# A change to a kernel

A Trainium2 kernel in raw Bass. Each change is traced through the code before it is run; then its result is given, and at the end why.

## The inputs

From the reference program:

~~~python
D_MODEL = 1024
BATCH = 1
SEQ = 512
DEPTH = 1
N_META = 16
SSM_WIDTH = D_MODEL // 2
SSM_GROUP = 16
SSM_GROUPS = SSM_WIDTH // SSM_GROUP
SSM_STATE = 64
MLSTM_WIDTH = D_MODEL // 2
MLSTM_HEADS = 4
MLSTM_HEAD_DIM = MLSTM_WIDTH // MLSTM_HEADS
MLSTM_CHUNK = 64
QK_CONV = 4
FFN_DIM = 2816
FFN_CONV = 3
NORM_EPS = 1e-6
PAD_LOG_INPUT_GATE = -1e4
IN_WIDTHS = (SSM_WIDTH, MLSTM_WIDTH, MLSTM_WIDTH, MLSTM_WIDTH, MLSTM_WIDTH, MLSTM_HEADS, MLSTM_HEADS, D_MODEL, D_MODEL)
IN_SPLITS = tuple(int(s) for s in np.cumsum(IN_WIDTHS)[:-1])
N_IN = int(sum(IN_WIDTHS))
HEAD_DIM = 64
N_HEADS = D_MODEL // HEAD_DIM
N_MOBA = N_HEADS // 4
N_FOX = (N_HEADS - N_MOBA) // 2
N_DIL = N_HEADS - N_MOBA - N_FOX
N_ALIBI = N_MOBA + N_DIL
MOBA_BLOCK = 256
MOBA_TOPK = 3
MOBA_QCHUNK = 32
FOX_QBLOCK = 128
DIL_PAIRS = ((128, 1), (512, 4), (2048, 16))
DIL_BLOCK = 128
D_FF = 4 * D_MODEL
QKV_COLS = 3 * D_MODEL
FOX_GATE_COLS = N_FOX * HEAD_DIM
W_MOBA = N_MOBA * HEAD_DIM
EPS = 1e-6
def setup_inputs(seed=0):
    out = dict(first_inputs(seed))
    for name, value in second_inputs(seed + 1).items():
        if name != "x":
            out[name + "_2"] = value
    return out
def setup_inputs(seed=0):
    import zlib
    import numpy as np
    out = dict(_drawn_inputs(seed))
    spreads = {}
    factors = {'g_mix_post': 3.292,
     'ssm_lambda_re': 8.0,
     'b_qk_conv': 4.444,
     'g_head_norm': 3.896,
     'g_ffn_pre': 3.214,
     'g_ffn_post': 4.757,
     'b_ffn_conv': 4.746,
     'attn_norm_2': 5.109,
     'b_forget_2': 3.489,
     'q_gain_2': 8.0,
     'k_gain_2': 8.0,
     'out_gain_2': 6.346,
     'mlp_norm_2': 4.356}
    for name, (base, spread) in spreads.items():
        noise = np.random.default_rng([zlib.crc32(name.encode()), seed]).standard_normal(out[name].shape)
        drawn = base * np.exp(spread * noise) if base else spread * noise
        out[name] = __import__('jax').numpy.asarray(drawn.astype(out[name].dtype))
    for name, factor in factors.items():
        out[name] = (out[name] * factor).astype(out[name].dtype)
    return out
~~~

## The kernel

This version passes the check below. Parts that the changes do not touch are left out, as marked.

~~~python
import math
from contextlib import contextmanager
import concourse.bass as bass
import numpy as np
from concourse import mybir
P = 128
D_MODEL = 1024
KT = D_MODEL // P
# ... lines 9 to 14 stand in the diff
STEP = 4
CHUNKS = T1 // STEP
SEG = CHUNKS // 2
# ... lines 18 to 20 left out
N_MOBA, N_FOX = 4, 6
# ... lines 22 to 27 left out
FOX_TILES = (2, 3, 4)
# ... lines 29 to 37 left out
U_U, U_GATES, U_Q, U_K, U_V, U_O, U_GA = 0, 4, 5, 9, 13, 17, 21
U_GLU = U_GA + 16
U_MERGE = U_GLU + 2
U_OUT = U_MERGE + KT
# ... lines 42 to 69 left out
        self.eng, self.steps, self.n, self.shift, self.last = eng, steps, {}, {}, None
# ... lines 71 to 75 left out
    def do(self, ins, sem=None):
        sem = sem or self.steps
        ins.then_inc(sem, 1)
        self.n[sem.name] = self.n.get(sem.name, 0) + 1
        self.last = (sem, self.value(sem))
# ... lines 81 to 85 left out
        before = dict(self.n)
# ... lines 87 to 91 left out
        for sem, k in per_trip.items():
# ... lines 93 to 100 left out
def build(nc, w_units, x_t, cols_in, consts_in, sel_in, ssm_b_in, ssm_c_in, alibi_in, dil_in, out):
# ... lines 102 to 104 left out
    def fixed(name, shape, dt=fp32):
# ... lines 106 to 109 left out
        at = place[0]
        place[0] += size
        return at
    def at(name, shape, where, dt=fp32):
# ... lines 114 to 119 left out
    hhi = fixed("h_hi", [KT, T1], f32r)
    hlo = fixed("h_lo", [KT, T1], f32r)
    Z2 = region(tile528)
    sq = [fixed(f"sq{j}", [T1]) for j in range(2)]
    acc = fixed("acc", [T1])
    rs = fixed("rs", [T1])
# ... lines 126 to 129 left out
    small = fixed("small", [500])
# ... lines 131 to 133 left out
    R = region(16 * T1 * 4 + 3 * 4 * T1 * 4)
# ... lines 135 to 144 left out
    ybhi = at("yb_hi", [HEADS1, T1], Z2, f32r)
    yblo = at("yb_lo", [HEADS1, T1], Z2 + 4 * T1 * 4, f32r)
    ysum = at("y_sum", [KT, T1], Z2)
    u = at("u", [CT, 4, CHUNKS], Zu)
    ya = at("y_a", [CT, T1], Zu)
    Wm = at("w_mlstm", [1360], Zu)
    num = at("num", [T1], Zu + 5440)
# ... lines 152 to 164 left out
    G = at("gates", [2 * KT, T1], R)
    og = at("o_gate", [HEADS1, T1], R + 16 * T1 * 4)
    yahi = at("ya_hi", [CT, T1], R + 20 * T1 * 4, f32r)
    yalo = at("ya_lo", [CT, T1], R + 24 * T1 * 4, f32r)
    fahi = at("ffn_hi", [KT, SEQ], R, f32r)
    falo = at("ffn_lo", [KT, SEQ], R + 16384, f32r)
    gp = [at(f"gate_pad{j}", [T1 + 2], R + 32768 + 2144 * j) for j in range(2)]
    cg = [at(f"gate_conv{j}", [SEQ], R + 37056 + 2048 * j) for j in range(2)]
    tup = [at(f"up{j}", [SEQ], R + 41152 + 2048 * j) for j in range(2)]
# ... lines 174 to 191 left out
    identr = at("ident_r", [P], Zv, f32r)
    maskr = at("mask_qk_r", [P], Zv + 512, f32r)
    dilr = at("dil_mask_r", [2, SEQ], Zv + 1024, f32r)
# ... lines 195 to 200 left out
    PS = nc.alloc_psum_tensor("ps", [P, 8, 512], fp32)
    sems = {}
    def sem(name):
        if name not in sems:
            sems[name] = nc.alloc_semaphore(name)
        return sems[name]
    raw_in = [sem(f"raw_in{j}") for j in range(RING)]
    hi_ready, lo_ready = sem("hi_ready"), sem("lo_ready")
    unit_done, evacuated = sem("unit_done"), sem("evacuated")
# ... lines 210 to 212 left out
    def sm(name):
        j = PAIRS * SLOTS.index("ni" if name == "ai" else name)
        return small[:, j:j + PAIRS]
    r2c = small[:, 0:20]
    esel = small[:, 300:300 + KT]
    nm, rsum, rinv = (small[:, 32 + 8 * j:40 + 8 * j] for j in range(3))
    gms, gy, gtmp = (small[:, 64 + 16 * j:76 + 16 * j] for j in range(3))
    def col(name, j=0, n=1, p0=0, p1=P):
# ... lines 221 to 226 stand in the diff
        return t.bitcast(fp32)
    def c_at(j):
# ... lines 229 to 231 left out
    QB = [(0, 0), (2, 0), (0, 128), (1, 0)]
    T_ORDER = (1, 3, 0, 2)
    block = nc.Block()
    with block as block:
# ... lines 236 to 263 left out
        def _(act):
# ... lines 265 to 274 left out
            def squares(norm, src, first_wait):
                for m in range(KT):
                    first_wait(m)
                    if m == 0:
                        act.wait_ge(sem("rs_ready"), norm)
                        A.do(dn.activation(acc[:, 0:src(0).shape[-1]], src(0), ACT.Square), sem("sq_ready"))
                    else:
                        if m >= 3:
                            act.wait_ge(sem("sq_added"), 6 * POST.index(norm) + m - 2)
                        A.do(dn.activation(sq[m % 2][:, 0:src(m).shape[-1]], src(m), ACT.Square), sem("sq_ready"))
            def tile_square(norm, m, src):
                if m == 0 and norm:
                    act.wait_ge(sem("rs_ready"), norm)
                if m >= 2:
                    act.wait_ge(sem("tile_summed"), (KT - 1) * PRE.index(norm) + m - 1)
                A.do(dn.activation(sq[m % 2][:, 0:src.shape[-1]], src, ACT.Square), sem("tile_sq"))
            def rsqrt(norm, n):
                act.wait_ge(sem("ms_ready"), norm + 1)
                A.do(dn.activation(acc[:, 0:n], rs[:, 0:n], ACT.Abs_reciprocal_sqrt), sem("rsqrt_ready"))
# ... lines 294 to 341 left out
            def conv_taps(m):
# ... lines 343 to 350 left out
                for k in range(1, 4):
                    if k == 3:
                        act.wait_ge(sem("tap_added"), 3 * m + 1)
                    A.do(dn.activation(sq[k % 2][:, 0:T1 - k], src[:, 0:T1 - k], ACT.Identity,
                                       scale=col("w_qk", 8 * (3 - k) + m)), sem("tap_ready"))
# ... lines 356 to 377 left out
            def mlstm_num(h):
                act.wait_ge(sem("nd_mm"), h + 1)
                if h:
                    act.wait_ge(sem("yb_lo"), h)
                A.do(dn.activation(two(acc[:, :]), PS[:, 6:8, 0:HALF], ACT.Square), sem("densq_ready"))
                A.do(dn.activation(two(num[:, :]), PS[:, 4:6, 0:HALF], ACT.Copy))
                A.do(dn.activation(two(sq[0][:, :]), PS[:, 4:6, 0:HALF], ACT.Square), sem("numsq_ready"))
            def mlstm_out(h):
# ... lines 386 to 392 stand in the diff
                    rsqrt(0, T1)
# ... lines 394 to 428 left out
                if n == K_AFTER:
                    act.wait_ge(sem("k_mm"), 1)
                    A.do(dn.activation(kst[:, :, :], PS[:, 4, :].rearrange("p (a b) -> p a b", a=CT), ACT.Copy), sem("k_out"))
                    act.wait_ge(sem("kz"), 1)
                    A.fence()
                    for s in range(STEP):
                        for g in range(4):
                            k = 32 * (STEP - s)
                            A.do(dn.activation(kblk[32 * s:32 * s + 32, :, g, 32 * s:P], kst[32 * g:32 * g + 32, :, 0:k],
                                               ACT.Copy), sem("k_ready") if g == 3 else None)
# ... lines 439 to 444 left out
                if n in VT_AFTER:
# ... lines 446 to 448 left out
                    A.do(dn.activation(vs[:, 0:4, P * j:P * j + P], PS[:, 6, :].rearrange("p (a b) -> p a b", a=4), ACT.Copy))
                    A.do(dn.activation(vs[0:16, 4, P * j:P * j + P], PS[0:16, 7, 0:P], ACT.Copy), sem("vs_ready"))
# ... lines 451 to 457 stand in the diff
                        A.do(dn.activation(yahi[:, j, :], ya[:, j, :], ACT.Copy), sem("ya_hi"))
                if n >= U_GA - 1:
# ... lines 460 to 466 stand in the diff
                split_hi(n + LOOK)
# ... lines 468 to 498 stand in the diff
                A.do(dn.activation(dst, tup[f % 2][:, :], ACT.Copy), sem("fa_hi"))
# ... lines 500 to 506 stand in the diff
                act.wait_ge(sem("conv2_ready"), rf + (f + 1))
# ... lines 508 to 565 left out
            def exps(i, hh):
# ... lines 567 to 570 left out
                for t in T_ORDER:
                    act.wait_ge(sem("max_ready"), 4 * h + BANK_DONE[t])
                    bank, c = QB[t]
# ... lines 574 to 584 left out
                act.wait_ge(sem("attn_done"), b // HD)
# ... lines 586 to 610 left out
            A.do(dn.activation(kbr[:, :], kbias[:, :], ACT.Copy), sem("bias_hi"))
            split_hi(gate_unit(1) + LOOK)
            split_hi(gate_unit(2) + LOOK)
            for j in range(3):
                act.wait_ge(evacuated, gate_unit(j) + 1)
                A.do(dn.activation(sgf[:, j, :], sgf[:, j, :], ACT.Sigmoid), sem("sgf_ready"))
            for i in range(1, KT):
                last = i == KT - 1
# ... lines 619 to 625 left out
                if last:
                    moba_gain(1)
                split_hi(qk_unit(i, 0) + LOOK)
                if i == KT - 3:
# ... lines 630 to 635 stand in the diff
                if i == KT - 2:
# ... lines 637 to 643 left out
            qk_rsqrt(KT - 1, 1)
# ... lines 645 to 650 stand in the diff
            split_hi(U_OA + 5)
# ... lines 652 to 659 left out
            for j in range(KB):
                act.wait_ge(sem("yt_mm"), KA + j + 1)
                A.do(dn.activation(ydhi[:, j, :], PS[:, 2 + j, :], ACT.Identity, scale=col("out_gain", KA + j)), sem("y2_hi"))
            for m in range(KT):
# ... lines 664 to 668 left out
                A.do(dn.activation(hhi[:, m, 0:SEQ], x[:, m, META:T1], ACT.Identity, scale=col("mlp_norm", m)), sem("h4_hi"))
                A.do(dn.activation(sqm[m][:, :], x[:, m, META:T1], ACT.Square), sem("tile_sq"))
# ... lines 671 to 697 left out
        def _(dve):
            Dv = Order(dve, dve_steps)
            v = nc.vector
            M, A_, S_ = ALU.mult, ALU.add, ALU.subtract
# ... lines 702 to 708 left out
            def tt(o, a, b, op, s=None):
                Dv.do(v.tensor_tensor(o, a, b, op), s)
            def ts(o, a, s1, s2, op0, op1=None, s=None):
                if op1 is None:
                    Dv.do(v.tensor_scalar(o, a, s1, None, op0), s)
                else:
                    Dv.do(v.tensor_scalar(o, a, s1, s2, op0, op1), s)
# ... lines 716 to 723 stand in the diff
                dve.wait_ge(sem("rsqrt_ready"), norm + 1)
                newton(rs[:, 0:n], acc[:, 0:n], sq[0][:, 0:n], rs[:, 0:n], sem("rs_ready"))
                Dv.fence()
            def newton(ms, y, tmp, dst, s=None):
                stt(tmp, y, -0.5, y, M, M)
# ... lines 729 to 736 left out
            Dv.do(v.memset(small[:, 490:491], EPS), sem("eps_set"))
# ... lines 738 to 855 left out
            def rotate(t, sg, back):
# ... lines 857 to 859 left out
                c0 = sg * SEG
# ... lines 861 to 897 left out
            def mlstm_probs(h):
# ... lines 899 to 902 left out
                for j, (bank, c) in {1: (5, 0), 2: (4, 0), 3: (4, 272), 4: (4, 416)}.items():
                    k = min(P, S_LEN[j])
                    w = Wm[0:k, S_OFF[j]:S_OFF[j] + S_LEN[j]]
                    stt(w, PS[0:k, bank, c:c + S_LEN[j]], sc, w, M, M, sem("p_ready") if j == 4 else None)
            def mlstm_den(h):
                dve.wait_ge(sem("densq_ready"), h + 1)
                Dv.fence()
                tt(acc[:, :], acc[:, :], sq[1][:, :], ALU.max, sem("den_used"))
                Dv.fence()
                ts(acc[:, :], acc[:, :], EPS, 1e-36, M, A_)
            def mlstm_out(h):
                dve.wait_ge(sem("ss_mm"), h + 1)
                Dv.fence()
                stt(two(acc[:, :]), PS[:, 4:6, 0:HALF], 1.0 / P, two(acc[:, :]), M, A_, sem("z_ready"))
                dve.wait_ge(sem("sd_ready"), h + 1)
                newton(acc[:, :], sq[1][:, :], sq[0][:, :], acc[:, :])
                Dv.fence()
                dve.wait_ge(sem("numsq_ready"), h + 1)
# ... lines 921 to 929 stand in the diff
                    rstd(0, T1)
# ... lines 931 to 934 left out
                if n == Y_AFTER[-1] + 1:
                    for j in range(CT):
                        dve.wait_ge(sem("ya_hi"), j + 1)
                        tt(yalo[:, j, :], ya[:, j, :], f32(yahi[:, j, :]), S_, sem("ya_lo"))
# ... lines 939 to 950 left out
                elif n < U_V:
                    if n == U_K:
                        dve.wait_ge(sem("c_ready"), STEP + 1)
                    tt(two(qk[:, n - U_Q, :]), pair(s), two(rs[:, :]), M, evacuated)
                elif n < U_O:
# ... lines 956 to 958 left out
                    if j == 3:
# ... lines 960 to 968 stand in the diff
                    discretise_1()
# ... lines 970 to 983 left out
                if n >= U_GA - 1:
                    h, k = divmod(n - (U_GA - 1), 4)
                    if h < HEADS1:
                        (lambda h: None, mlstm_probs, mlstm_den, mlstm_out)[k](h)
# ... lines 988 to 1006 stand in the diff
                    s = (U_MERGE + j) % 2
# ... lines 1008 to 1027 stand in the diff
                    if m < KT:
                        tt(ysum[:, m, 0:n], ysum[:, m, 0:n], rs[:, 0:n], M)
                    if m:
                        dve.wait_ge(sem(hi), m)
                        stt(hlo[:, m - 1, 0:n], x[:, m - 1, c0:T1], col(pre, m - 1), f32(hhi[:, m - 1, 0:n]), M, S_, sem(lo))
                    if m < KT:
# ... lines 1034 to 1042 stand in the diff
                tt(tup[f % 2][:, :], tup[f % 2][:, :], cg[f % 2][:, :], M, sem("fa_pre"))
            def ffn_lo(f, rf, fl, rfl):
                dve.wait_ge(sem("fa_hi"), rf + (f + 1))
                pick = (slice(None), slice(fl, fl + 1) if isinstance(rfl, int) else bass.ds(rfl + fl, 1), slice(None))
                tt(falo[pick].rearrange("p a b -> p (a b)"), tup[f % 2][:, :],
                   f32(fahi[pick].rearrange("p a b -> p (a b)")), S_, sem("fa_lo"))
            def ffn_pair(s, r, f, rf, fl, rfl):
# ... lines 1050 to 1060 stand in the diff
                if fl:
                    ffn_lo(f - 1, rf, fl - 1, rfl)
# ... lines 1063 to 1069 stand in the diff
                    ffn_pair(s0 + 2 * q, 0, f0 + q, 0, q, 0)
                with Dv.loop(tiles // 2 - 1, {lo_ready: 4, evacuated: 4, sem("fa_pre"): 2, sem("fa_lo"): 2}) as i:
# ... lines 1072 to 1125 left out
            def qk_norm(i, w):
                dve.wait_ge(sem("qrs_ready"), 2 * i + w + 1)
                Dv.fence()
                newton(sq[w][:, 0:SEQ], (acc, rows)[w][:, 0:SEQ], qtmp[:, :], sq[w][:, 0:SEQ])
                Dv.fence()
                if i >= 2:
                    dve.wait_ge(sem("qk_mm"), 2 * (i - 1))
                stt((qa, ka)[w][i % 2][:, :], qr[w][:, :], col(("q_gain", "k_gain")[w], i), sq[w][:, 0:SEQ], M, M,
                    sem("aug_ready"))
# ... lines 1135 to 1157 left out
                   rinv[:, 4 * hh:4 * hh + 4].unsqueeze(2).to_broadcast([P, 4, HD]), M, sem("attn_done"))
# ... lines 1159 to 1169 left out
            def fox_gate(m):
# ... lines 1171 to 1173 left out
                bank = qk_unit(0, 0 if m == FOX_TILES[-1] else 1) % 2
# ... lines 1175 to 1179 left out
            def out_part(m):
                n = U_OA + m
                dve.wait_ge(unit_done, n + 1)
                tt(x[:, m, META:T1], x[:, m, META:T1], PS[:, n % 2, :], A_, evacuated)
# ... lines 1184 to 1199 left out
            for i in range(1, KT):
                last = i == KT - 1
# ... lines 1202 to 1220 left out
                qk_ms(i, 0)
                split_lo(qk_unit(i, 1) + LOOK)
# ... lines 1223 to 1229 stand in the diff
            qk_ms(KT - 1, 1)
# ... lines 1231 to 1264 stand in the diff
            for j in range(KB):
                dve.wait_ge(sem("y2_hi"), KA + j + 1)
                stt(ydlo[:, j, :], PS[:, 2 + j, :], col("out_gain", KA + j), f32(ydhi[:, j, :]), M, S_, sem("y2_lo"))
            def h4_lo(m):
                dve.wait_ge(sem("h4_hi"), m + 1)
                stt(hlo[:, m, 0:SEQ], x[:, m, META:T1], col("mlp_norm", m), f32(hhi[:, m, 0:SEQ]), M, S_, sem("h4_lo"))
            for j in range(KT // 2):
# ... lines 1272 to 1274 left out
                for o in range(2):
                    m = 2 * j + o
                    tt(x[:, m, META:T1], x[:, m, META:T1], PS[:, OB_BANK[n % 2] + o, :], A_, evacuated if o else sem("x3_even"))
# ... lines 1278 to 1324 left out
        def _(pool):
# ... lines 1326 to 1328 left out
            M, A_, S_ = ALU.mult, ALU.add, ALU.subtract
            def tt(o, a, b, op, s=None):
                Po.do(g.tensor_tensor(o, a, b, op), s)
            def post_norm(norm, n):
                for m in range(1, KT - 1):
                    pool.wait_ge(sem("sq_ready"), KT * POST.index(norm) + m + 1)
                    Po.fence()
                    tt(acc[:, 0:n], acc[:, 0:n], sq[m % 2][:, 0:n], A_, sem("sq_added"))
# ... lines 1337 to 1362 left out
            for j in range(STEP):
# ... lines 1364 to 1375 left out
                tt(dn_, t3[2], t3[3], S_, sem("c_step"))
            pool.wait_ge(sem("bt_mm"), 2 * CT)
            Po.do(g.memset(kblk[:, :, :, :], 0.0), sem("kz"))
            for m in range(2 * HEADS1):
                for k in range(1, 4):
                    pool.wait_ge(sem("tap_ready"), 3 * m + k)
                    Po.fence()
                    tt(cv[m % 2][:, k:T1], cv[m % 2][:, k:T1], sq[k % 2][:, 0:T1 - k], A_, sem("tap_added"))
# ... lines 1384 to 1388 left out
            for h in range(HEADS1):
                pool.wait_ge(sem("bc_done"), h + 1)
                if h:
                    pool.wait_ge(sem("nd_mm"), h)
                Po.fence()
# ... lines 1394 to 1400 stand in the diff
                    src, dst = gp[f % 2], cg[f % 2]
                    w = [col("ffn_conv", 4 * f + k) for k in range(4)]
# ... lines 1403 to 1405 left out
                    Po.do(g.tensor_scalar(dst[:, :], src[:, META:META + SEQ], w[0], w[3], M, A_))
# ... lines 1407 to 1414 left out
            pool.wait_ge(sem("yb_lo"), HEADS1)
# ... lines 1416 to 1433 left out
        def _(pe):
            mm = nc.tensor.matmul
            def unit(s, r, xhi, xlo, outs, ready=None, base=0, blocks=None, last_of_unit=True, after=None):
                blocks = blocks or [(k, k) for k in range(KT)]
                for b, (kw, kx) in enumerate(blocks):
                    if ready is not None:
                        pe.wait_ge(ready, base + kx + 1)
                    w = slice(kw * P, kw * P + P)
                    for a, (wt, xt) in enumerate(((whi, xhi), (whi, xlo), (wlo, xhi))):
                        for o, c0, n in outs:
                            ins = mm(o, wt[:, s % RING, w], xt[:, kx, c0:c0 + n], start=(b == 0 and a == 0),
                                     stop=(b == len(blocks) - 1 and a == 2))
                    if last_of_unit and b == len(blocks) - 1:
                        ins.then_inc(unit_done, 1)
                    if after is not None:
                        after(b)
# ... lines 1450 to 1452 left out
                    pe.wait_ge(evacuated, r + (s - 1))
# ... lines 1454 to 1461 stand in the diff
            def post_stat(norm, n):
                pe.wait_ge(sem("sq_added"), 6 * (POST.index(norm) + 1))
                column_sums(n, acc, True, False)
                pe.wait_ge(sem("sq_ready"), KT * (POST.index(norm) + 1))
                column_sums(n, sq[1], False, True).then_inc(sem("stat_mm"), 1)
            def tile_sum(norm, n, m):
                pe.wait_ge(sem("tile_sq"), KT * PRE.index(norm) + m + 1)
                column_sums(n, sqm[m] if norm == 5 else sq[m % 2], m == 0, m == KT - 1).then_inc(sem("tile_summed" if m < KT - 1 else "stat_mm"), 1)
# ... lines 1470 to 1481 left out
            def b_transposes(ri):
# ... lines 1483 to 1485 left out
                for t in range(CT):
                    if ri:
                        pe.wait_ge(sem("bt_copied"), t + 1)
                    for g in range(4):
                        c = 32 * (4 * t + g)
                        for s in range(STEP):
                            q = 32 * (STEP - 1 - s)
                            ins = mm(PS[q:q + 32, 4 + t, P * g:P * g + P], b_pow[s][:, ri, c:c + 32], ident, start=True, stop=True,
                                     tile_position=(0, q))
# ... lines 1495 to 1518 left out
            def ssm_kernel():
# ... lines 1520 to 1522 left out
                for t in range(CT):
                    for g in range(4):
                        q = slice(32 * g, 32 * g + 32)
                        c = slice(32 * (4 * t + g), 32 * (4 * t + g) + 32)
                        mm(PS[q, 4, P * t:P * t + 32], ident[:, q], dmat[:, t, :], start=True, stop=True,
                           tile_position=(0, 32 * g))
# ... lines 1529 to 1533 left out
            def ssm_out(t):
# ... lines 1535 to 1541 left out
                for s in range(STEP):
                    c0 = CHUNKS * (s % 2)
                    for term in range(3):
                        for g in range(4):
# ... lines 1546 to 1550 left out
                            ins = mm(PS[q, 4 + s // 2, c0:c0 + CHUNKS], lhs, rhs, start=(term == 0), stop=(term == 2),
                                     skip_group_check=True, tile_position=(0, 32 * g))
# ... lines 1553 to 1598 left out
            def mlstm_norm(h):
                pe.wait_ge(sem("numsq_ready"), h + 1)
                for k in range(2):
                    ins = mm(PS[:, 4 + k, 0:HALF], ones, sq[0][:, HALF * k:HALF * k + HALF], start=True, stop=True)
                ins.then_inc(sem("ss_mm"), 1)
            pe.wait_ge(sem("consts_in"), 16)
            for n in range(U_GLU):
                begin(n)
# ... lines 1607 to 1613 stand in the diff
                    b_transposes(B_AFTER.index(n))
# ... lines 1615 to 1624 left out
                if n >= U_GA - 1:
                    h, k = divmod(n - (U_GA - 1), 4)
# ... lines 1627 to 1629 left out
            pe.wait_ge(sem("den_used"), HEADS1)
# ... lines 1631 to 1644 stand in the diff
            pe.wait_ge(sem("ya2_lo"), CT)
            for s in (U_MERGE, U_MERGE + 1):
                branch(s, 0)
            for s in range(U_MERGE + 2, U_OUT):
                begin(s)
# ... lines 1650 to 1672 stand in the diff
            s0, f0 = U_FFN, 0
# ... lines 1674 to 1696 left out
            def wide(s, r=0, ready=None, norm=None):
                begin(s, r)
                unit(s, r, hhi, hlo, [(PS[:, s % 2, :], 0, SEQ)], ready,
                     after=(lambda b: tile_sum(norm, SEQ, b)) if norm else None)
# ... lines 1701 to 1706 left out
            def qk_stat(i, w):
                pe.wait_ge(sem("qsq_ready"), 2 * i + w + 1)
                mm(PS[:, qk_unit(i, w) % 2, :], blk64, sq[w][:, 0:SEQ], start=True, stop=True).then_inc(sem("qstat_mm"), 1)
            def scores(i):
                pe.wait_ge(sem("aug_ready"), 2 * i + 2)
                pe.wait_ge(sem("bias_lo"), 2)
                pe.wait_ge(sem("masks_ready"), 4)
                pe.wait_ge(sem("dil_low"), 1)
                rows_of = (slice(0, 64), slice(64, 128))
                for ts in (T_ORDER[:2], T_ORDER[2:]):
                    if ts[0] == 0 and i:
                        pe.wait_ge(sem("attn_done"), 2 * i)
                    for t in ts:
                        bank, c = QB[t]
                        w = P * (t + 1)
                        for hh in range(2):
                            mm(PS[:, 2 + 3 * hh + bank, c:c + w], selr[rows_of[hh], i, :], kbr[rows_of[hh], 0:w],
                               start=(t != 2), stop=True, skip_group_check=True, tile_position=(64 * hh, 0))
# ... lines 1725 to 1738 stand in the diff
                        for hh in range(2):
                            r = rows_of[hh]
                            ins = mm(PS[:, 2 + 3 * hh + bank, c:c + w], qa[i % 2][r, P * t:P * t + P], ka[i % 2][r, 0:w],
                                     start=False, stop=True, skip_group_check=True, tile_position=(64 * hh, 0))
                    ins.then_inc(sem("qk_mm"), 1)
            def p_transposes(i, hh):
                h = 2 * i + hh
                b = 2 + 3 * hh
                for t in T_ORDER:
                    bank, c = QB[t]
# ... lines 1749 to 1753 left out
            def values(i, hh):
# ... lines 1755 to 1759 left out
                for t in range(4):
                    bank, c = QB[t]
# ... lines 1762 to 1780 left out
            def out_part(m):
                s = U_OA + m
                begin(s)
                unit(s, 0, hhi, hlo, [(PS[:, s % 2, :], 0, SEQ)], sem("y2_lo") if m == 0 else None, 0,
                     [(k, k) for k in range(KA)])
# ... lines 1786 to 1793 left out
            for i in range(1, KT):
                last = i == KT - 1
# ... lines 1796 to 1802 left out
                if last:
                    group_tile(1)
                if i >= 2:
                    values(i - 2, 1)
                if last:
                    group_tile(2)
                scores(i - 1)
                if last:
                    group_tile(3)
                qk_stat(i, 0)
                pe.wait_ge(sem("qms_ready"), 2 * i)
                if last:
                    pe.wait_ge(sem("yfox_pre"), 2)
                wide(qk_unit(i, 1))
                if last:
# ... lines 1818 to 1822 left out
            pe.wait_ge(sem("qms_ready"), 2 * KT - 1)
# ... lines 1824 to 1839 stand in the diff
            pe.wait_ge(sem("attn_done"), HEADS2)
# ... lines 1841 to 1866 left out
def kernel(x, meta_tokens, g_mix_pre, g_mix_post, w_in, b_gates, ssm_lambda_re, ssm_lambda_im, ssm_b_re, ssm_b_im,
# ... lines 1868 to 1872 left out
    def unit(w, m, k0=0, n=KT):
        t = np.zeros((P, KT, P), np.float32)
        t[:, :n] = w[P * k0:P * (k0 + n), P * m:P * m + P].reshape(n, P, P).transpose(1, 0, 2)
        return t.reshape(P, KT * P)
    w1, w2 = np.asarray(w_in)[0], np.asarray(w_in_2)[0]
    c0 = SSM_W + 4 * 512
# ... lines 1879 to 1892 left out
    for tiles in FFN_CHUNKS:
# ... lines 1894 to 1971 left out
~~~

## The check

Each version is built for the chip and then run in the instruction-level simulator with its race detector on. The run must end, and the outputs must be finite and agree with the reference within bounds. A version can fail by a data race, a semaphore race, a deadlock, NaN or inf, wrong values, a read of memory that it has not written, or a refusal by the build. The simulator fills memory that was never written with NaN and refuses most reads of bytes that still belong to an earlier tile.

## Change 1, to the kernel above

~~~diff
--- before.py
+++ after.py
@@ -9,6 +9,9 @@
 SEQ, META = 512, 16
 T1 = SEQ + META
 HALF = T1 // 2
+T0 = 12
+TW = T1 - T0
+TH = TW // 2
 SSM_W, SSM_GROUP, SSM_STATE = 512, 16, 64
 PAIRS = SSM_W // SSM_GROUP // 2
 CT = SSM_W // P
@@ -221,6 +224,8 @@
         return cols[p0:p1, COL[name] + j:COL[name] + j + n]
     def pair(slot):
         return PS[:, 2 * slot:2 * slot + 2, 0:HALF]
+    def late(slot):
+        return PS[:, 2 * slot:2 * slot + 2, 0:TH]
     def two(t):
         return t.rearrange("p (a b) -> p a b", a=2)
     def f32(t):
@@ -386,7 +391,7 @@
                 act.wait_ge(sem("z_ready"), h + 1)
                 A.do(dn.activation(sq[1][:, :], acc[:, :], ACT.Abs_reciprocal_sqrt), sem("sd_ready"))
                 act.wait_ge(sem("yb_pre"), h + 1)
-                A.do(dn.activation(ybhi[:, h, :], num[:, :], ACT.Copy), sem("yb_hi"))
+                A.do(dn.activation(ybhi[:, h, T0:T1], num[:, T0:T1], ACT.Copy), sem("yb_hi"))
             for n in range(U_GLU):
                 split_hi(n + LOOK)
                 if n == 0:
@@ -451,7 +456,7 @@
                 if U_O <= n < U_GA:
                     j = n - U_O
                     act.wait_ge(evacuated, n + 1)
-                    A.do(dn.activation(og[:, j, :], og[:, j, :], ACT.Sigmoid), sem("og_ready"))
+                    A.do(dn.activation(og[:, j, T0:T1], og[:, j, T0:T1], ACT.Sigmoid), sem("og_ready"))
                 if n == Y_AFTER[-1]:
                     act.wait_ge(sem("ya_ready"), CT)
                     for j in range(CT):
@@ -460,7 +465,7 @@
                     h, k = divmod(n - (U_GA - 1), 4)
                     if n >= U_GA:
                         act.wait_ge(evacuated, n + 1)
-                        A.do(dn.activation(G[:, n - U_GA, :], G[:, n - U_GA, :], ACT.Sigmoid), sem("g_ready"))
+                        A.do(dn.activation(G[:, n - U_GA, T0:T1], G[:, n - U_GA, T0:T1], ACT.Sigmoid), sem("g_ready"))
                     if h < HEADS1:
                         (mlstm_weights, lambda h: None, mlstm_num, mlstm_out)[k](h)
             for n in range(U_GLU, U_MERGE):
@@ -468,31 +473,31 @@
             act.wait_ge(unit_done, U_MERGE)
             for m in range(CT):
                 s = (U_GLU + m // 2) % 2
-                view = pair(s) if m % 2 == 0 else PS[:, 4 + 2 * s:6 + 2 * s, 0:HALF]
+                view = late(s) if m % 2 == 0 else late(2 + s)
                 if m >= 2:
                     act.wait_ge(sem("ya2_pre"), m - 1)
-                A.do(dn.activation(two(sq[m % 2][:, :]), view, ACT.Sigmoid), evacuated if m % 2 else sem("glu_sg"))
+                A.do(dn.activation(two(sq[m % 2][:, T0:T1]), view, ACT.Sigmoid), evacuated if m % 2 else sem("glu_sg"))
             for m in range(CT):
                 act.wait_ge(sem("ya2_pre"), m + 1)
-                A.do(dn.activation(yahi[:, m, :], ya[:, m, :], ACT.Copy), sem("ya2_hi"))
+                A.do(dn.activation(yahi[:, m, T0:T1], ya[:, m, T0:T1], ACT.Copy), sem("ya2_hi"))
             act.wait_ge(sem("s_mm"), HEADS1)
             act.dma_start(x[:, :, :], x_t.rearrange("p (a b) -> p a b", a=KT)).then_inc(sem("x_again"), 16)
             with A.loop(2, {hi_ready: 4, sem("mg_hi"): 4}) as i:
                 for j in range(4):
                     split_hi(U_MERGE + j + LOOK, i * 4)
                     act.wait_ge(sem("mg_pre"), i * 4 + (j + 1))
-                    A.do(dn.activation(hhi[:, bass.ds(i * 4 + j, 1), :].rearrange("p a b -> p (a b)"),
-                                       sq[j % 2][:, :], ACT.Copy), sem("mg_hi"))
+                    A.do(dn.activation(hhi[:, bass.ds(i * 4 + j, 1), T0:T1].rearrange("p a b -> p (a b)"),
+                                       sq[j % 2][:, T0:T1], ACT.Copy), sem("mg_hi"))
             A.do(dn.activation(small[:, 481:482], small[:, 490:491], ACT.Abs_reciprocal_sqrt))
             with A.loop(2, {hi_ready: 4}) as i:
                 for j in range(4):
                     split_hi(U_OUT + j + LOOK, i * 4)
-            squares(1, lambda m: ysum[:, m, :], lambda m: act.wait_ge(evacuated, U_OUT + m + 1))
-            rsqrt(1, T1)
+            squares(1, lambda m: ysum[:, m, 0:TW], lambda m: act.wait_ge(evacuated, U_OUT + m + 1))
+            rsqrt(1, TW)
             for m in range(KT):
                 act.wait_ge(sem("x1_ready"), m + 1)
-                A.do(dn.activation(hhi[:, m, :], x[:, m, :], ACT.Identity, scale=col("g_ffn_pre", m)), sem("h2_hi"))
-                tile_square(2, m, x[:, m, :])
+                A.do(dn.activation(hhi[:, m, 0:TW], x[:, m, T0:T1], ACT.Identity, scale=col("g_ffn_pre", m)), sem("h2_hi"))
+                tile_square(2, m, x[:, m, T0:T1])
             def ffn_hi(f, rf, fl, rfl):
                 act.wait_ge(sem("fa_pre"), rf + (f + 1))
                 dst = fahi[:, fl, :] if isinstance(rfl, int) else fahi[:, bass.ds(rfl + fl, 1), :].rearrange("p a b -> p (a b)")
@@ -500,7 +505,7 @@
             def ffn_pair(s, r, f, rf, fl, rfl):
                 split_hi(s + LOOK, r)
                 if f == 0:
-                    rsqrt(2, T1)
+                    rsqrt(2, TW)
                 if fl:
                     ffn_hi(f - 1, rf, fl - 1, rfl)
                 split_hi(s + 1 + LOOK, r)
@@ -630,6 +635,7 @@
                     group_squares(0)
                 if i == KT - 2:
                     group_squares(1)
+                A.do(dn.activation(small[:, 481:482], small[:, 490:491], ACT.Exp))
                 exps(i - 1, 0)
                 exps(i - 1, 1)
                 qk_rsqrt(i, 0)
@@ -645,6 +651,7 @@
             pt_copy(KT - 2, 1)
             split_hi(U_OA + 2)
             split_hi(U_OA + 3)
+            A.do(dn.activation(small[:, 481:482], small[:, 490:491], ACT.Exp))
             exps(KT - 1, 0)
             exps(KT - 1, 1)
             split_hi(U_OA + 4)
@@ -716,8 +723,8 @@
             def stt(o, a, sc, b, op0, op1, s=None):
                 Dv.do(v.scalar_tensor_tensor(out=o, in0=a, scalar=sc, in1=b, op0=op0, op1=op1), s)
             def rstd(norm, n):
-                shape = (lambda t: two(t[:, :])) if n == T1 else (lambda t: t[:, 0:SEQ])
-                sums = PS[:, 4:6, 0:HALF] if n == T1 else PS[:, 4, :]
+                shape = (lambda t: two(t[:, 0:n])) if n != SEQ else (lambda t: t[:, 0:SEQ])
+                sums = PS[:, 4:6, 0:n // 2] if n != SEQ else PS[:, 4, :]
                 dve.wait_ge(sem("stat_mm"), norm + 1)
                 Dv.fence()
                 ts(shape(rs), sums, 1.0 / D_MODEL, EPS, M, A_, sem("ms_ready"))
@@ -921,9 +928,9 @@
                 tt(num[:, :], num[:, :], acc[:, :], M)
                 Dv.fence()
                 dve.wait_ge(sem("og_ready"), h + 1)
-                stt(num[:, :], num[:, :], col("g_head", h), og[:, h, :], M, M, sem("yb_pre"))
+                stt(num[:, T0:T1], num[:, T0:T1], col("g_head", h), og[:, h, T0:T1], M, M, sem("yb_pre"))
                 dve.wait_ge(sem("yb_hi"), h + 1)
-                tt(yblo[:, h, :], num[:, :], f32(ybhi[:, h, :]), S_, sem("yb_lo"))
+                tt(yblo[:, h, T0:T1], num[:, T0:T1], f32(ybhi[:, h, T0:T1]), S_, sem("yb_lo"))
             for n in range(U_GLU):
                 split_lo(n + LOOK)
                 if n == 0:
@@ -960,9 +967,9 @@
                         dve.wait_ge(sem("vt_mm"), 1)
                     tt(two(vT[j][:, :]), pair(s), two(rs[:, :]), M, evacuated)
                 elif n < U_GA:
-                    tt(two(og[:, n - U_O, :]), pair(s), two(rs[:, :]), M, evacuated)
+                    tt(two(og[:, n - U_O, T0:T1]), late(s), two(rs[:, T0:T1]), M, evacuated)
                 else:
-                    tt(two(G[:, n - U_GA, :]), pair(s), two(rs[:, :]), M, evacuated)
+                    tt(two(G[:, n - U_GA, T0:T1]), late(s), two(rs[:, T0:T1]), M, evacuated)
                 if n == 0:
                     step_sizes()
                 if n == 1:
@@ -988,19 +995,19 @@
             for n in range(U_GLU, U_MERGE):
                 split_lo(n + LOOK)
             for m in range(CT):
-                tt(ya[:, m, :], f32(yahi[:, m, :]), f32(yalo[:, m, :]), A_)
+                tt(ya[:, m, T0:T1], f32(yahi[:, m, T0:T1]), f32(yalo[:, m, T0:T1]), A_)
                 if m % 2:
                     dve.wait_ge(evacuated, U_GLU + m // 2 + 1)
                 else:
                     dve.wait_ge(sem("glu_sg"), m // 2 + 1)
                 Dv.fence()
-                tt(ya[:, m, :], ya[:, m, :], sq[m % 2][:, :], M, sem("ya2_pre"))
+                tt(ya[:, m, T0:T1], ya[:, m, T0:T1], sq[m % 2][:, T0:T1], M, sem("ya2_pre"))
             for m in range(CT):
                 dve.wait_ge(sem("ya2_hi"), m + 1)
-                tt(yalo[:, m, :], ya[:, m, :], f32(yahi[:, m, :]), S_, sem("ya2_lo"))
+                tt(yalo[:, m, T0:T1], ya[:, m, T0:T1], f32(yahi[:, m, T0:T1]), S_, sem("ya2_lo"))
             Dv.n[evacuated.name] += U_MERGE - U_GLU
             def gslice(k):
-                return two(G[:, bass.ds(k, 1), :].rearrange("p a b -> p (a b)"))
+                return two(G[:, bass.ds(k, 1), T0:T1].rearrange("p a b -> p (a b)"))
             dve.wait_ge(sem("g_ready"), 2 * KT)
             with Dv.loop(2, {lo_ready: 4, evacuated: 4, sem("mg_pre"): 4, sem("mg_lo"): 4, dve_steps: 4}) as i:
                 for j in range(4):
@@ -1008,20 +1015,20 @@
                     split_lo(U_MERGE + j + LOOK, i * 4)
                     dve.wait_ge(unit_done, i * 4 + (U_MERGE + j + 1))
                     Dv.fence()
-                    tt(two(sq[j % 2][:, :]), pair(s), gslice(i * 4 + j), M)
-                    tt(two(num[:, :]), PS[:, 4 + 2 * s:6 + 2 * s, 0:HALF], gslice(i * 4 + (KT + j)), M, evacuated)
+                    tt(two(sq[j % 2][:, T0:T1]), late(s), gslice(i * 4 + j), M)
+                    tt(two(num[:, T0:T1]), late(2 + s), gslice(i * 4 + (KT + j)), M, evacuated)
                     Dv.fence()
-                    tt(sq[j % 2][:, :], sq[j % 2][:, :], num[:, :], A_, sem("mg_pre"))
+                    tt(sq[j % 2][:, T0:T1], sq[j % 2][:, T0:T1], num[:, T0:T1], A_, sem("mg_pre"))
                     dve.wait_ge(sem("mg_hi"), i * 4 + (j + 1))
-                    one = (slice(None), bass.ds(i * 4 + j, 1), slice(None))
-                    tt(hlo[one].rearrange("p a b -> p (a b)"), sq[j % 2][:, :],
+                    one = (slice(None), bass.ds(i * 4 + j, 1), slice(T0, T1))
+                    tt(hlo[one].rearrange("p a b -> p (a b)"), sq[j % 2][:, T0:T1],
                        f32(hhi[one].rearrange("p a b -> p (a b)")), S_, sem("mg_lo"))
             with Dv.loop(2, {lo_ready: 4, evacuated: 4}) as i:
                 for j in range(4):
                     split_lo(U_OUT + j + LOOK, i * 4)
                     dve.wait_ge(unit_done, i * 4 + (U_OUT + j + 1))
-                    Dv.do(v.tensor_copy(two(ysum[:, bass.ds(i * 4 + j, 1), :].rearrange("p a b -> p (a b)")),
-                                        pair((U_OUT + j) % 2)), evacuated)
+                    Dv.do(v.tensor_copy(two(ysum[:, bass.ds(i * 4 + j, 1), 0:TW].rearrange("p a b -> p (a b)")),
+                                        late((U_OUT + j) % 2)), evacuated)
             def residual(norm, gain, n, c0, ready, hi, lo, pre):
                 rstd(norm, n)
                 for m in range(KT + 1):
@@ -1034,9 +1041,7 @@
                         Dv.fence()
                         stt(x[:, m, c0:T1], ysum[:, m, 0:n], col(gain, m), x[:, m, c0:T1], M, A_, sem(ready))
             dve.wait_ge(sem("x_again"), 16)
-            residual(1, "g_mix_post", T1, 0, "x1_ready", "h2_hi", "h2_lo", "g_ffn_pre")
-            for j in range(2):
-                Dv.do(v.memset(gp[j][:, 0:2], 0.0))
+            residual(1, "g_mix_post", TW, T0, "x1_ready", "h2_hi", "h2_lo", "g_ffn_pre")
             def ffn_mul(f, rf):
                 dve.wait_ge(sem("gl_ready"), rf + (f + 1))
                 Dv.fence()
@@ -1050,11 +1055,11 @@
                 p = f % 2
                 split_lo(s + LOOK, r)
                 if f == 0:
-                    rstd(2, T1)
+                    rstd(2, TW)
                 dve.wait_ge(unit_done, r + (s + 1))
                 if f >= 2:
                     dve.wait_ge(sem("conv2_ready"), rf + (f - 1))
-                tt(two(gp[p][:, 2:T1 + 2]), pair(s % 2), two(rs[:, :]), M, evacuated)
+                tt(two(gp[p][:, T0 + 2:T1 + 2]), late(s % 2), two(rs[:, 0:TW]), M, evacuated)
                 if fl:
                     ffn_mul(f - 1, rf)
                 split_lo(s + 1 + LOOK, r)
@@ -1063,7 +1068,7 @@
                 dve.wait_ge(unit_done, r + (s + 2))
                 if f >= 2:
                     dve.wait_ge(sem("fa_lo"), rf + (f - 1))
-                tt(tup[p][:, :], PS[:, 2 * ((s + 1) % 2), :], rs[:, META:T1], M, evacuated)
+                tt(tup[p][:, :], PS[:, 2 * ((s + 1) % 2), :], rs[:, META - T0:TW], M, evacuated)
             s0, f0 = U_FFN, 0
             for c, tiles in enumerate(FFN_CHUNKS):
                 for q in range(2):
@@ -1223,7 +1228,8 @@
                 if i == KT - 2:
                     group_norm(1, 0, 2)
                 qk_evac(i, 1)
-                qk_norm(i, 0)
+                if not last:
+                    qk_norm(i, 0)
             fox_gate(4)
             for m in range(4):
                 y_lo(m)
@@ -1231,34 +1237,35 @@
             y_lo(4)
             pt_copy(KT - 2, 0)
             pt_copy(KT - 2, 1)
+            qk_norm(KT - 1, 0)
             qk_norm(KT - 1, 1)
             split_lo(U_OA + 2)
             out_part(0)
             split_lo(U_OA + 3)
             attn_out(KT - 2, 0)
             attn_out(KT - 2, 1)
+            out_part(1)
             maxima(KT - 1, 0)
             maxima(KT - 1, 1)
-            out_part(1)
             split_lo(U_OA + 4)
             out_part(2)
             split_lo(U_OA + 5)
+            out_part(3)
             pt_copy(KT - 1, 0)
             pt_copy(KT - 1, 1)
-            out_part(3)
             split_lo(U_OA + 6)
+            out_part(4)
             attn_out(KT - 1, 0)
             attn_out(KT - 1, 1)
-            out_part(4)
             split_lo(U_OA + 7)
-            out_part(5)
-            out_part(6)
             group_ms(2, 3)
             group_norm(2, 2, 3)
             Dv.fence()
             a, b = GROUPS[2]
             for t in range(4):
                 ts(yq[:, t, a:b], yq[:, t, a:b], gms[:, 8 + t:9 + t], 0.0, M, A_, sem("dil_scaled"))
+            out_part(5)
+            out_part(6)
             out_part(7)
             split_lo(U_OB)
             split_lo(U_OB + 1)
@@ -1394,7 +1401,7 @@
                 for j in range(5):
                     k = min(P, S_LEN[j])
                     tt(Wm[0:k, S_OFF[j]:S_OFF[j] + k], sq[0][0:k, P * j:P * j + k], mask_st[0:k, 0:k], A_, sem("diag_done"))
-            post_norm(1, T1)
+            post_norm(1, TW)
             s0, f = U_FFN, 0
             for tiles in FFN_CHUNKS:
                 for q in range(tiles):
@@ -1454,8 +1461,11 @@
             def halves(s, b0=None):
                 b = 2 * (s % 2) if b0 is None else b0
                 return [(PS[:, b + h, 0:HALF], HALF * h, HALF) for h in range(2)]
+            def late_halves(s, b0=None, c0=T0):
+                b = 2 * (s % 2) if b0 is None else b0
+                return [(PS[:, b + h, 0:TH], c0 + TH * h, TH) for h in range(2)]
             def column_sums(n, src, start, stop):
-                outs = [(4, 0, HALF), (5, HALF, HALF)] if n == T1 else [(4, 0, SEQ)]
+                outs = [(4, 0, n // 2), (5, n // 2, n // 2)] if n != SEQ else [(4, 0, SEQ)]
                 for b, c0, k in outs:
                     ins = mm(PS[:, b, 0:k], ones, src[:, c0:c0 + k], start=start, stop=stop)
                 return ins
@@ -1607,7 +1617,7 @@
                 if n == 0:
                     unit(n, 0, hhi, hlo, halves(n), sem("h1_lo"), after=lambda b: tile_sum(0, T1, b))
                 else:
-                    unit(n, 0, hhi, hlo, halves(n))
+                    unit(n, 0, hhi, hlo, halves(n) if n < U_O else late_halves(n))
                 if 1 <= n <= CT:
                     turn_tokens(n - 1)
                 if n in B_AFTER:
@@ -1631,14 +1641,14 @@
             pe.wait_ge(sem("ya_lo"), CT)
             for n in range(U_GLU, U_MERGE):
                 begin(n)
-                unit(n, 0, yahi, yalo, halves(n), None, 0, [(k, k) for k in range(4)], False)
-                unit(n, 0, yahi, yalo, halves(n, 4 + 2 * (n % 2)), None, 0, [(4 + k, k) for k in range(4)])
+                unit(n, 0, yahi, yalo, late_halves(n), None, 0, [(k, k) for k in range(4)], False)
+                unit(n, 0, yahi, yalo, late_halves(n, 4 + 2 * (n % 2)), None, 0, [(4 + k, k) for k in range(4)])
             pe.wait_ge(sem("yb_lo"), HEADS1)
             def branch(s, b):
                 if b:
-                    unit(s, 0, ybhi, yblo, halves(s, 4 + 2 * (s % 2)), None, 0, [(4 + k, k) for k in range(4)], False)
+                    unit(s, 0, ybhi, yblo, late_halves(s, 4 + 2 * (s % 2)), None, 0, [(4 + k, k) for k in range(4)], False)
                 else:
-                    unit(s, 0, yahi, yalo, halves(s), None, 0, [(k, k) for k in range(4)])
+                    unit(s, 0, yahi, yalo, late_halves(s), None, 0, [(k, k) for k in range(4)])
             for s in (U_MERGE, U_MERGE + 1):
                 begin(s)
                 branch(s, 1)
@@ -1650,23 +1660,23 @@
                 branch(s, 1)
                 branch(s, 0)
             begin(U_OUT)
-            unit(U_OUT, 0, hhi, hlo, halves(U_OUT), sem("mg_lo"))
+            unit(U_OUT, 0, hhi, hlo, late_halves(U_OUT), sem("mg_lo"))
             for n in range(U_OUT + 1, U_OUT + 4):
                 begin(n)
-                unit(n, 0, hhi, hlo, halves(n))
+                unit(n, 0, hhi, hlo, late_halves(n))
             for n in range(U_OUT + 4, U_FFN):
                 begin(n)
-                unit(n, 0, hhi, hlo, halves(n))
-            post_stat(1, T1)
+                unit(n, 0, hhi, hlo, late_halves(n))
+            post_stat(1, TW)
             def ffn_gate(s, r):
                 begin(s, r)
                 if isinstance(r, int) and s == U_FFN:
-                    unit(s, r, hhi, hlo, halves(s), sem("h2_lo"), after=lambda b: tile_sum(2, T1, b))
+                    unit(s, r, hhi, hlo, late_halves(s, c0=0), sem("h2_lo"), after=lambda b: tile_sum(2, TW, b))
                 else:
-                    unit(s, r, hhi, hlo, halves(s))
+                    unit(s, r, hhi, hlo, late_halves(s, c0=0))
             def ffn_up(s, r):
                 begin(s, r)
-                unit(s, r, hhi, hlo, [(PS[:, 2 * (s % 2), :], META, SEQ)])
+                unit(s, r, hhi, hlo, [(PS[:, 2 * (s % 2), :], META - T0, SEQ)])
             def down(s, r, xhi, xlo, o, ready=None, base=0, tiles=KT):
                 begin(s, r)
                 unit(s, r, xhi, xlo, [(o, 0, SEQ)], ready, base, [(k, k) for k in range(tiles)])
@@ -1725,14 +1735,15 @@
                     for t in ts:
                         bank, c = QB[t]
                         w = P * (t + 1)
-                        for hh in range(2):
+                        for hh, part in ((0, 0), (1, 1), (0, 1), (1, 0)):
+                            r = rows_of[part]
                             if 2 * i + hh < N_MOBA + N_FOX:
-                                mm(PS[:, 2 + 3 * hh + bank, c + w - P:c + w], identr[:, :], maskr[:, :], start=False, stop=True,
-                                   skip_group_check=True)
+                                mm(PS[:, 2 + 3 * hh + bank, c + w - P:c + w], identr[r, :], maskr[r, :], start=False, stop=True,
+                                   skip_group_check=True, tile_position=(64 * part, 0))
                             else:
-                                for part in range(2):
-                                    mm(PS[:, 2 + 3 * hh + bank, c:c + w], identr[:, :], dilr[:, part, P * (3 - t):SEQ],
-                                       start=False, stop=True, skip_group_check=True)
+                                for k in range(2):
+                                    mm(PS[:, 2 + 3 * hh + bank, c:c + w], identr[r, :], dilr[r, k, P * (3 - t):SEQ],
+                                       start=False, stop=True, skip_group_check=True, tile_position=(64 * part, 0))
                     for t in ts:
                         bank, c = QB[t]
                         w = P * (t + 1)
@@ -1824,16 +1835,16 @@
             out_part(0)
             values(KT - 2, 0)
             values(KT - 2, 1)
-            scores(KT - 1)
             pe.wait_ge(sem("qms_ready"), 2 * KT)
             out_part(1)
+            scores(KT - 1)
             out_part(2)
+            out_part(3)
             p_transposes(KT - 1, 0)
             p_transposes(KT - 1, 1)
-            out_part(3)
+            out_part(4)
             values(KT - 1, 0)
             values(KT - 1, 1)
-            out_part(4)
             out_part(5)
             out_part(6)
             out_part(7)
~~~

### Trace

1. Hunks in order.
   - New constants are T0=12, TW=516, TH=258, and `late(slot)` views 258 columns of two banks.
   - In ACT, yb, og, G, GLU, ya2 and merge are narrowed to T0:T1. Norms 1 and 2 run at TW, and h2 is stored at columns 0:TW.
   - ACT gains `ACT.Exp` on `small[:, 481:482]` before each pair of `exps` calls.
   - In DVE, `rstd` is generalised. og, G, ya, merge, ysum and the residual are narrowed, the gp memset is dropped, and gp is written from T0+2.
   - DVE's `qk_norm(KT-1,0)` moves after `pt_copy(KT-2)`, and the `out_part` calls move.
   - Pool runs `post_norm(1, TW)`.
   - PE gains `late_halves` and new `column_sums` widths. Mask matmuls are split into 64-row tiles, and `scores(KT-1)` and the `out_part` calls move.

2. Do the late halves cover what is consumed? `late_halves` gives columns 12:270 and 270:528, into banks b and b+1 at 0:258. `late(s)` reads 0:258 of both. `two(t[:, T0:T1])` splits 516 into 2×258, so token order agrees. `late(2 + s)` is banks 4+2s and 5+2s, the pair named by `4 + 2 * (n % 2)`. For U_GLU (37) s=1, so banks 6 and 7 are both written and read. Each output is 258 fp32, inside a 2 KiB bank.

3. Are the narrowed operands written first?
   - PE reads yahi, yalo, ybhi and yblo at 12:528; ACT and DVE write at least those columns.
   - G and og are evacuated, gated by Sigmoid and read over T0:T1 alone.
   - For U_OUT, hhi and hlo are written at T0:T1 (`slice(T0, T1)`) and read with c0=T0.
   - The first GLU `tt` rebuilds ya from full-width yahi and yalo.

   No new read meets an unwritten column.

4. Norm 1. `squares` takes `src(0).shape[-1]` = 516, so acc and sq are filled at 0:516. Pool sums 0:516, and `column_sums` reads 0:258 and 258:516 into banks 4 and 5. `rstd` reads `PS[:, 4:6, 0:258]`, and rsqrt and newton use 0:516. Callers with n=528 get 264 halves and n=512 takes the single-bank form. `residual` with c0=12 pairs `ysum[:, m, 0:516]` with `x[:, m, 12:528]`. Wait counts are unchanged.

5. FFN. h2 column 0 is token 12. `late_halves(s, c0=0)` reads 0:516. `gp[:, 14:530]` receives tokens 12 to 527, each token t at t+2. `ffn_up` reads 4:516, tokens 16 to 527, scaled by `rs[:, 4:516]`, which is 512 wide. The printed first tap reads `src[:, 16:528]`. A three-tap causal convolution starting there needs tokens 14 and 15, both written. The removed memset covered columns 0:2, below that first tap. The later taps are left out, but a positive shift starts above 16.

6. Does dropping the memset lose an order? gp lies over G tile 15 and og, last read by DVE in the merge and `mlstm_out`. The first new gp write is DVE's own, after `rstd(2, TW)` with its fence. The two removed increments leave the `Order` count by the same `do` calls. The merge loop still makes one unnamed step per j, four per trip, matching `dve_steps: 4`.

7. `G[:, bass.ds(k, 1), T0:T1].rearrange("p a b -> p (a b)")` now merges a row of 516 inside a stride of 528. Is that expressible? Dimension a has count 1, so its stride never applies and one run of 516 results. The same holds for ysum and the hhi slice. How the builder treats this is not printed, which leaves a small risk.

8. Exp warm-up. Column 490 is set to EPS under `eps_set`, and an earlier ACT instruction already reads it. Column 481 is its scratch. The printed second-phase views (32 to 108, and `esel` from 300) miss both. The Trainium skill's ScalarE page says a table switch costs time only, with loads inserted before an activation that needs one.

9. Split masks. Contracting rows 0:64 and 64:128 of identr with the same rows of the mask sums to the whole mask. The dilated form adds both k terms per half, so the values hold. Bits: `start=False` follows the bias write, which covers the columns. Operands start at partitions 0 and 64, matching `tile_position`.

10. Can different row tiles write one bank at once? The Trainium skill's PSUM page warns that two row tiles may collide there. The order is (bank A, tile 0), (B, 1), (A, 1), (B, 0). The third needs tile 1, busy with the second. The TensorE page says matmuls start and end in program order, so the first has ended by then. The fourth starts no earlier than the third, after the second. For the dilated heads each entry is two matmuls of one tile and the argument repeats.
    - At t=0 to t=2, both in bank offset 0, A's last writer is (A,1). The next (A,0) must follow (B,0) on tile 0, behind it in order.
    - The following QK pair is (A,0), (B,1), with the same result.
    - Entry from the bias pair keeps tile hh in bank hh, so it also clears.

    How the simulator judges this is not shown, so it stays the sharpest exposure.

11. Tail cycle check. `begin(s)` waits for evacuation of unit s-2.
    - PE runs op0, values(6), op1, scores(7), op2, op3, transposes(7), op4, values(7), op5 to op7.
    - DVE runs op0, attn_out(6), op1, maxima(7), op2, op3, pt_copy(7), op4, attn_out(7), group work, op5 to op7.
    - PE op3 needs evacuated op1, which precedes maxima. The hi part of OA+3 precedes `exps` on ACT. PE op4 needs op2 evacuated and hi OA+4 after `exps`, whose maxima come from scores(7), already issued.

    Every wait points backwards.

12. Could group work ahead of op5 stall? PE reaches op6 with op4 evacuated and only op7 waits for op5. `group_ms` uses the per-token columns gms that scale `yq[:, t, a:b]`, apparently filled by ACT's `group_squares` after attn_done. values(7) precede op5 on PE, so attn_done does not need op5. The ACT lines there and the body of `group_ms` are left out, and nothing printed closes a cycle.

13. Moved `qk_norm(7,0)`: it waits qrs_ready 15 and qk_mm 12 (scores 0 to 5, two each), both available. Its inputs acc and sq[0] must survive `fox_gate(4)`, `y_lo` and `pt_copy`. Printed writers of sq and acc do not intervene, though the bodies are partly left out. scores(7) still waits aug_ready 16. The bank of the last QK statistic is guarded by qms_ready 16 before op1.

14. Weighing: widths, offsets and counts agree throughout, and no printed line yields a certain fault. The riskiest new access is the row-tiled mask write into a shared bank, closed by the alternating order in `for hh, part in ((0, 0), (1, 1), (0, 1), (1, 0))`. Lesser exposure lies in the left-out bodies around the moved norm. The forecast is a pass.

Verdict before the run: it passes the check (chance of passing: 77 in 100).

### Result

The version failed with a data race.

~~~text
PsumBankConflict: PSUM bank conflict (core 0): PE WRITE(ps) and the earlier PE WRITE(ps) both use PSUM bank 4, partitions 0-31, and nothing orders them: the earlier instruction is PE instruction #5798 and engine PE is only synchronized with PE instructions through #5745. PSUM collision: two Tensor Engine matmuls from different row tiles (stationary operands at SBUF partitions 0 and 64, tiling mode 64x128) write the same PSUM bank quadrant (partitions 0-127 and 0-127) without ordering. The PE array runs different row tiles of one tiling mode concurrently; on trn2 this is NRT error 1004 (PSUM_COLLISION) at 4 or more fp32 columns per matmul and silently wrong sums at 1-2 columns.
Prior Instruction I-10657 :  PE Matmult out=[dt.float32@ps_set+2176:[[4096, 128], [1, 128]]] in=[dt.float32r@mask_qk_r_145_set:[[128, 64], [1, 128]], dt.float32r@ident_r_144_set:[[128, 64], [1, 128]]] start_tensor_calc=False stop_tensor_calc=True tile_size=(64, 128) tile_position=(0, 0) 
Current Instruction I-10659 :  PE Matmult out=[dt.float32@ps_set+2176:[[4096, 128], [1, 128]]] in=[dt.float32r@mask_qk_r_145_set+8192:[[128, 64], [1, 128]], dt.float32r@ident_r_144_set+8192:[[128, 64], [1, 128]]] start_tensor_calc=False stop_tensor_calc=True tile_size=(64, 128) tile_position=(64, 0) 
~~~

## Trying a fix

The message sets I-10657 (row tile 0) against I-10659 (row tile 64). Offset 2176 is 4 * 512 + 128: bank 4, column 128, which is `hh = 0`, `t = 1`, with `QB[1] = (2, 0)` and `w = 256`. The list `((0, 0), (1, 1), (0, 1), (1, 0))` puts one matmul between them, in the other bank; it waits for nothing, and PE is synchronized only through #5745. Step 10 of the trace took program order for completion. The change's split mask loop set this off, in its dilated branch too. A repair can keep both row tiles out of one bank, or put a wait or an explicit drain between them. Every mask sum needs all 128 rows, so one full-height matmul for each term supplies it without waits. Bias and QK writes keep tile `64 * hh` in head `hh`'s own banks and stay as they are.

~~~diff
--- before.py
+++ after.py
@@ -1736,13 +1736,12 @@
                         bank, c = QB[t]
                         w = P * (t + 1)
-                        for hh, part in ((0, 0), (1, 1), (0, 1), (1, 0)):
-                            r = rows_of[part]
+                        for hh in range(2):
                             if 2 * i + hh < N_MOBA + N_FOX:
-                                mm(PS[:, 2 + 3 * hh + bank, c + w - P:c + w], identr[r, :], maskr[r, :], start=False, stop=True,
-                                   skip_group_check=True, tile_position=(64 * part, 0))
+                                mm(PS[:, 2 + 3 * hh + bank, c + w - P:c + w], identr[:, :], maskr[:, :], start=False, stop=True,
+                                   skip_group_check=True)
                             else:
-                                for k in range(2):
-                                    mm(PS[:, 2 + 3 * hh + bank, c:c + w], identr[r, :], dilr[r, k, P * (3 - t):SEQ],
-                                       start=False, stop=True, skip_group_check=True, tile_position=(64 * part, 0))
+                                for part in range(2):
+                                    mm(PS[:, 2 + 3 * hh + bank, c:c + w], identr[:, :], dilr[:, part, P * (3 - t):SEQ],
+                                       start=False, stop=True, skip_group_check=True)
                     for t in ts:
                         bank, c = QB[t]
~~~

The mask writes again use the full-height form of the passing version, so no two 64-row tiles meet in one bank; the bias and QK tiles stay one per head. No semaphore count or space total changes. The remaining risk is a fault hidden behind this one: the moved `qk_norm(KT - 1, 0)` holds `acc` and `sq[0]` across left-out bodies, and the reordered tail has not been shown to run. Its printed waits close no cycle, so a pass is likelier. Chance of passing: 83 in 100.

The patched version passed the check.

The run confirms that removing the 64-row mask tiles ends the race, and the check finds no second fault in the moved tail. The patch cures the fault and adds no semaphore. It gives up one part of the change, the split of the mask matmuls; the rest stays. No single other hunk is proven alone, and the patched version was not run on a chip.

## Why change 1 failed

The deciding rule is in the message and on the Trainium skill's PSUM page: different row tiles may not access one bank at the same time, and software must synchronise them. Before the change, `identr[:, :]` and `maskr[:, :]` spanned all 128 rows, and the row-tiled bias and QK matmuls kept one tile to each head's banks.

The hazard is real on a chip where such writes overlap. Whether this alternating order overlaps them was not run there, so harm is unclear.

The trace in hindsight. Step 10 found the right pair, (A, 0) and (A, 1), then closed it: "The third needs tile 1, busy with the second". That assumes the third starts only when the second has fully ended. The Trainium skill's TensorE page says that a matmul's drain overlaps the next one's fill, so back-to-back gaps are N cycles, without the drain. In-order starts and ends therefore do not prove that the first has finished writing when the third begins. No semaphore stands between the two in the printed loop.

Step 10 closes four other cases by the same argument: (B, 1) against (B, 0), the dilated pairs, the passage from `t = 0` to `t = 2` in one bank, and the following QK pair. Those closures fail for the same reason. Step 14 repeats the false closure.

To carry over. Where matmuls run in row tiles, tabulate bank and 32-partition quadrant against row tile for each output. If one quadrant of a bank receives two row tiles in the same tiling mode, PE queue order or an interleaved issue order does not count as the required synchronisation.
